# Operand turn-ahead depth in the branch projection stage (`branches`)

A Trainium2 kernel in raw Bass, reviewed for correctness before it was run.

## The reference

~~~python
import jax, jax.numpy as jnp
from jax import lax
import numpy as np
D_MODEL = 1024
BATCH = 1
SEQ = 1024
DEPTH = 1
DEC_BATCH = 1
DEC_SEQ = 32
PAST_LEN = 256
CHUNK = 64
N_HEADS_ATT = 16
HEAD_DIM = 64
ATT_WIDTH = N_HEADS_ATT * HEAD_DIM
ATT_SCALE = HEAD_DIM ** -0.5
Q_BLOCK = 128
SSM_EXPAND = 2
D_INNER = SSM_EXPAND * D_MODEL
SSM_HEAD_DIM = 64
N_HEADS_SSM = D_INNER // SSM_HEAD_DIM
N_GROUPS = 8
D_STATE = 128
CONV_W = 4
CONV_DIM = D_INNER + 2 * N_GROUPS * D_STATE
D_FF = 4 * D_MODEL
D_PROJ = 3 * ATT_WIDTH + N_HEADS_ATT + D_INNER + CONV_DIM + N_HEADS_SSM + 2 * D_MODEL
EPS = 1e-6
kernel_name = 'fox_ssd_hybrid_stream_step'
def _rmsnorm(x, w):
    xf = x.astype(jnp.float32)
    y = xf * lax.rsqrt(jnp.mean(xf * xf, axis=-1, keepdims=True) + EPS)
    return (y * w.astype(jnp.float32)).astype(x.dtype)
def _split_proj(proj):
    sizes = (ATT_WIDTH, ATT_WIDTH, ATT_WIDTH, N_HEADS_ATT, D_INNER, CONV_DIM, N_HEADS_SSM, D_MODEL, D_MODEL)
    parts = []
    start = 0
    for s in sizes:
        parts.append(proj[..., start:start + s])
        start += s
    return parts
def _fox_attend(q, cq, qpos, k, v, ck, kpos):
    s = jnp.einsum('bqhd,bkhd->bhqk', q, k, preferred_element_type=jnp.float32) * ATT_SCALE
    bias = jnp.swapaxes(cq, 1, 2)[:, :, :, None] - jnp.swapaxes(ck, 1, 2)[:, :, None, :]
    mask = kpos[None, :] <= qpos[:, None]
    s = jnp.where(mask, s + bias, -jnp.inf)
    p = jax.nn.softmax(s, axis=-1)
    return jnp.einsum('bhqk,bkhd->bqhd', p.astype(v.dtype), v)
def _fox_prompt(q, k, v, logf):
    b, T, H, d = q.shape
    c = jnp.cumsum(logf, axis=1)
    pos = jnp.arange(T)
    nb = T // Q_BLOCK
    qs = q.reshape(b, nb, Q_BLOCK, H, d).swapaxes(0, 1)
    cs = c.reshape(b, nb, Q_BLOCK, H).swapaxes(0, 1)
    ps = pos.reshape(nb, Q_BLOCK)
    def blk(args):
        qb, cb, pb = args
        return _fox_attend(qb, cb, pb, k, v, c, pos)
    o = lax.map(blk, (qs, cs, ps))
    return o.swapaxes(0, 1).reshape(b, T, H, d)
def _causal_conv(xbc, conv_past, conv_w, conv_b):
    T = xbc.shape[1]
    xin = jnp.concatenate([conv_past.astype(xbc.dtype), xbc], axis=1)
    out = conv_b
    for i in range(CONV_W):
        out = out + xin[:, i:i + T] * conv_w[i]
    return jax.nn.silu(out), xin[:, T:]
def _ssd(x, dt, A, Bm, Cm, h0):
    b, T, H, P = x.shape
    G, N = Bm.shape[2], Bm.shape[3]
    R = H // G
    L = min(CHUNK, T)
    nc = T // L
    f32 = jnp.float32
    xc = x.astype(f32).reshape(b, nc, L, G, R, P)
    dtc = dt.astype(f32).reshape(b, nc, L, G, R)
    Bc = Bm.astype(f32).reshape(b, nc, L, G, N)
    Cc = Cm.astype(f32).reshape(b, nc, L, G, N)
    acum = jnp.cumsum(dtc * A.astype(f32).reshape(G, R), axis=2)
    tri = jnp.tril(jnp.ones((L, L), dtype=bool))[:, :, None, None]
    seg = acum[:, :, :, None] - acum[:, :, None, :]
    decay = jnp.exp(jnp.where(tri, seg, -jnp.inf))
    cb = jnp.einsum('bclgn,bcsgn->bclsg', Cc, Bc)
    m = cb[..., None] * decay * dtc[:, :, None]
    y_diag = jnp.einsum('bclsgr,bcsgrp->bclgrp', m, xc)
    w_state = jnp.exp(acum[:, :, -1:] - acum) * dtc
    states = jnp.einsum('bclgn,bclgrp->bcgrpn', Bc, xc * w_state[..., None])
    chunk_decay = jnp.exp(acum[:, :, -1])
    def step(h, inp):
        dec, st = inp
        return h * dec[..., None, None] + st, h
    h_last, h_prev = lax.scan(step, h0.astype(f32).reshape(b, G, R, P, N),
                              (jnp.moveaxis(chunk_decay, 1, 0), jnp.moveaxis(states, 1, 0)))
    h_prev = jnp.moveaxis(h_prev, 0, 1)
    y_off = jnp.einsum('bclgn,bcgrpn->bclgrp', Cc, h_prev) * jnp.exp(acum)[..., None]
    y = (y_diag + y_off).reshape(b, T, H, P)
    return y, h_last.reshape(b, H, P, N)
def _layer(x, past, params):
    (norm1_w, w_in, b_f, q_norm_w, k_norm_w, conv_w, conv_b, dt_bias, A_log, D_skip,
     ssm_norm_w, w_pa, w_pb, w_out, norm2_w, w_up, w_down) = params
    f32 = jnp.float32
    b, T, _ = x.shape
    xn = _rmsnorm(x, norm1_w)
    proj = xn @ w_in
    q, k, v, f_raw, z, xbc, dt_raw, g_att, g_ssm = _split_proj(proj)
    q = _rmsnorm(q.reshape(b, T, N_HEADS_ATT, HEAD_DIM), q_norm_w)
    k = _rmsnorm(k.reshape(b, T, N_HEADS_ATT, HEAD_DIM), k_norm_w)
    v = v.reshape(b, T, N_HEADS_ATT, HEAD_DIM)
    logf = jax.nn.log_sigmoid(f_raw.astype(f32) + b_f.astype(f32))
    if past is None:
        att = _fox_prompt(q, k, v, logf)
        conv_past = jnp.zeros((b, CONV_W - 1, CONV_DIM), x.dtype)
        h0 = jnp.zeros((b, N_HEADS_SSM, SSM_HEAD_DIM, D_STATE), f32)
    else:
        k_past, v_past, logf_past, conv_past, h0 = past
        n_past = k_past.shape[1]
        k_all = jnp.concatenate([k_past.astype(k.dtype), k], axis=1)
        v_all = jnp.concatenate([v_past.astype(v.dtype), v], axis=1)
        c_all = jnp.cumsum(jnp.concatenate([logf_past.astype(f32), logf], axis=1), axis=1)
        att = _fox_attend(q, c_all[:, n_past:], n_past + jnp.arange(T), k_all, v_all, c_all,
                          jnp.arange(n_past + T))
    xbc_c, conv_new = _causal_conv(xbc, conv_past, conv_w, conv_b)
    xs = xbc_c[..., :D_INNER]
    Bm = xbc_c[..., D_INNER:D_INNER + N_GROUPS * D_STATE].reshape(b, T, N_GROUPS, D_STATE)
    Cm = xbc_c[..., D_INNER + N_GROUPS * D_STATE:].reshape(b, T, N_GROUPS, D_STATE)
    dt = jax.nn.softplus(dt_raw.astype(f32) + dt_bias.astype(f32))
    A = -jnp.exp(A_log.astype(f32))
    xh = xs.reshape(b, T, N_HEADS_SSM, SSM_HEAD_DIM)
    y, h_new = _ssd(xh, dt, A, Bm, Cm, h0)
    y = y + xh.astype(f32) * D_skip.astype(f32)[:, None]
    y = y.reshape(b, T, D_INNER) * jax.nn.silu(z.astype(f32))
    yg = y.reshape(b, T, N_GROUPS, D_INNER // N_GROUPS)
    yg = yg * lax.rsqrt(jnp.mean(yg * yg, axis=-1, keepdims=True) + EPS)
    y_ssm = (yg.reshape(b, T, D_INNER) * ssm_norm_w.astype(f32)).astype(x.dtype)
    merged = (jax.nn.sigmoid(g_att) * (att.reshape(b, T, ATT_WIDTH) @ w_pa)
              + jax.nn.sigmoid(g_ssm) * (y_ssm @ w_pb))
    x = x + merged @ w_out
    h = _rmsnorm(x, norm2_w)
    x = x + jnp.square(jax.nn.relu(h @ w_up)) @ w_down
    new_state = (k, v, logf.astype(x.dtype), conv_new, h_new.astype(x.dtype))
    return x, new_state
def _stack(states, i):
    return jnp.stack([s[i] for s in states], axis=0)
def setup_inputs(seed: int = 0) -> dict:
    key = jax.random.key(seed)
    ks = jax.random.split(key, 32)
    f32 = jnp.float32
    def nrm(k, shape, scale):
        return jax.random.normal(k, shape, f32) * scale
    dt0 = jnp.exp(jax.random.uniform(ks[16], (DEPTH, N_HEADS_SSM), f32, np.log(1e-3), np.log(1e-1)))
    return {
        'x_prompt': nrm(ks[0], (BATCH, SEQ, D_MODEL), 1.0),
        'x_sample': nrm(ks[1], (DEC_BATCH, DEC_SEQ, D_MODEL), 1.0),
        'cache_k': nrm(ks[2], (DEPTH, DEC_BATCH, PAST_LEN, N_HEADS_ATT, HEAD_DIM), 1.0),
        'cache_v': nrm(ks[3], (DEPTH, DEC_BATCH, PAST_LEN, N_HEADS_ATT, HEAD_DIM), 1.0),
        'cache_logf': jax.nn.log_sigmoid(3.0 + nrm(ks[4], (DEPTH, DEC_BATCH, PAST_LEN, N_HEADS_ATT), 0.5)),
        'state_conv': nrm(ks[5], (DEPTH, DEC_BATCH, CONV_W - 1, CONV_DIM), 1.0),
        'state_ssm': nrm(ks[6], (DEPTH, DEC_BATCH, N_HEADS_SSM, SSM_HEAD_DIM, D_STATE), 0.1),
        'norm1_w': 1.0 + nrm(ks[7], (DEPTH, D_MODEL), 0.02),
        'w_in': nrm(ks[8], (DEPTH, D_MODEL, D_PROJ), D_MODEL ** -0.5),
        'b_f': 3.0 + nrm(ks[9], (DEPTH, N_HEADS_ATT), 0.3),
        'q_norm_w': 1.0 + nrm(ks[10], (DEPTH, HEAD_DIM), 0.02),
        'k_norm_w': 1.0 + nrm(ks[11], (DEPTH, HEAD_DIM), 0.02),
        'conv_w': nrm(ks[12], (DEPTH, CONV_W, CONV_DIM), 0.5),
        'conv_b': nrm(ks[13], (DEPTH, CONV_DIM), 0.02),
        'dt_bias': dt0 + jnp.log(-jnp.expm1(-dt0)),
        'A_log': jnp.log(jax.random.uniform(ks[14], (DEPTH, N_HEADS_SSM), f32, 1.0, 16.0)),
        'D_skip': 1.0 + nrm(ks[15], (DEPTH, N_HEADS_SSM), 0.1),
        'ssm_norm_w': 1.0 + nrm(ks[17], (DEPTH, D_INNER), 0.02),
        'w_pa': nrm(ks[18], (DEPTH, ATT_WIDTH, D_MODEL), ATT_WIDTH ** -0.5),
        'w_pb': nrm(ks[19], (DEPTH, D_INNER, D_MODEL), D_INNER ** -0.5),
        'w_out': nrm(ks[20], (DEPTH, D_MODEL, D_MODEL), D_MODEL ** -0.5),
        'norm2_w': 1.0 + nrm(ks[21], (DEPTH, D_MODEL), 0.02),
        'w_up': nrm(ks[22], (DEPTH, D_MODEL, D_FF), D_MODEL ** -0.5),
        'w_down': nrm(ks[23], (DEPTH, D_FF, D_MODEL), D_FF ** -0.5),
    }
def reference(x_prompt, x_sample, cache_k, cache_v, cache_logf, state_conv, state_ssm,
              norm1_w, w_in, b_f, q_norm_w, k_norm_w, conv_w, conv_b, dt_bias, A_log, D_skip,
              ssm_norm_w, w_pa, w_pb, w_out, norm2_w, w_up, w_down):
    yp = x_prompt
    ys = x_sample
    states_p = []
    states_s = []
    for l in range(DEPTH):
        params = (norm1_w[l], w_in[l], b_f[l], q_norm_w[l], k_norm_w[l], conv_w[l], conv_b[l],
                  dt_bias[l], A_log[l], D_skip[l], ssm_norm_w[l], w_pa[l], w_pb[l], w_out[l],
                  norm2_w[l], w_up[l], w_down[l])
        yp, st_p = _layer(yp, None, params)
        ys, st_s = _layer(ys, (cache_k[l], cache_v[l], cache_logf[l], state_conv[l], state_ssm[l]), params)
        states_p.append(st_p)
        states_s.append(st_s)
    k_prompt = _stack(states_p, 0)
    v_prompt = _stack(states_p, 1)
    logf_prompt = _stack(states_p, 2)
    conv_prompt = _stack(states_p, 3)
    ssm_prompt = _stack(states_p, 4)
    k_sample = _stack(states_s, 0)
    v_sample = _stack(states_s, 1)
    logf_sample = _stack(states_s, 2)
    conv_sample = _stack(states_s, 3)
    ssm_sample = _stack(states_s, 4)
    return (yp, ys, k_prompt, v_prompt, logf_prompt, conv_prompt, ssm_prompt,
            k_sample, v_sample, logf_sample, conv_sample, ssm_sample)
_drawn_inputs = setup_inputs
def setup_inputs(seed=0):
    import zlib
    import numpy as np
    out = dict(_drawn_inputs(seed))
    spreads = {}
    factors = {'cache_logf': 64.0,
     'q_norm_w': 25.447,
     'k_norm_w': 7.646,
     'ssm_norm_w': 5.325,
     'norm2_w': 3.241}
    for name, (base, spread) in spreads.items():
        noise = np.random.default_rng([zlib.crc32(name.encode()), seed]).standard_normal(out[name].shape)
        drawn = base * np.exp(spread * noise) if base else spread * noise
        out[name] = __import__('jax').numpy.asarray(drawn.astype(out[name].dtype))
    for name, factor in factors.items():
        out[name] = (out[name] * factor).astype(out[name].dtype)
    return out
~~~

## The kernel before

This version passed the check below.

Parts that the change does not touch are left out, as marked.

~~~python
from contextlib import ExitStack
import numpy as np
import concourse.bass as bass
from concourse import mybir
F32 = mybir.dt.float32
F32R = mybir.dt.float32r
BF16 = mybir.dt.bfloat16
ALU = mybir.AluOpType
ACT = mybir.ActivationFunctionType
AX = mybir.AxisListType
P = 128
D = 1024
KB = D // P
TP = 1024
TS = 32
PAST = 256
T = TP + TS
NT = TP // P
TW = (NT + 1) * P
TT = T // 3
H = 16
HD = 64
DI = 2048
HS = 32
G = 8
N = 128
GH = HS // G
GW = DI // G
CW = 4
CD = DI + 2 * G * N
FF = 4 * D
KEYS = TP + PAST + TS
FS = 512
EPS = 1e-6
NEG = -1e30
C_Q, C_K, C_V, C_F = 0, D, 2 * D, 3 * D
C_Z = C_F + H
C_X = C_Z + DI
C_B = C_X + DI
C_C = C_B + G * N
C_DT = C_X + CD
C_GA = C_DT + HS
DPROJ = C_GA + 2 * D
PW = 256
# ... lines 45 to 55 left out
class Core:
    def __init__(self, nc, ctx):
        self.nc, self.ctx = nc, ctx
        self.banks = ctx.enter_context(nc.psum_tensor("banks", [P, 8, 512], F32))
        self.ident = ctx.enter_context(nc.sbuf_tensor("ident", [P, P], F32))
        self.identb = ctx.enter_context(nc.sbuf_tensor("identb", [P, P], BF16))
        self.maskb = ctx.enter_context(nc.sbuf_tensor("maskb", [P, P], BF16))
        self.maskT = ctx.enter_context(nc.sbuf_tensor("maskT", [P, P], F32))
        self.raw = ctx.enter_context(nc.sbuf_tensor("w_raw", [P, KB * PW], F32))
        self.whi = [ctx.enter_context(nc.sbuf_tensor(f"w_hi{b}", [P, KB * PW], F32R)) for b in range(2)]
        self.wlo = [ctx.enter_context(nc.sbuf_tensor(f"w_lo{b}", [P, KB * PW], F32R)) for b in range(2)]
        self.passed = ctx.enter_context(nc.semaphore("passed"))
    def semaphores(self, ctx, tag):
# ... lines 69 to 73 left out
        def new(name):
            held.append(self.nc.alloc_semaphore(f"{tag}_{name}"))
# ... lines 76 to 102 left out
def norm_split(core, tag, srcs, hi, lo, norm_w, following):
    nc = core.nc
    AHEAD = 2
    with ExitStack() as ctx:
        sb = lambda n, s, dt=F32: ctx.enter_context(nc.sbuf_tensor(f"{tag}_{n}", s, dt))
# ... lines 108 to 354 left out
class HeadNormTm:
    HEADS = PW // HD
    GROUPS = 5
    CACHED = 4
    B_TURNED = 4
# ... lines 360 to 525 left out
class Decays:
    FR, DR = slice(0, H), slice(32, 32 + HS)
    R = 64
    TURNS = 39
    def __init__(self, core, sb, sem, hi, lo, w_in, b_f, dt_bias, a_log, cache_logf, logf_to, q_bias, k_bias, acum_d, keep):
        self.core, self.nc, self.hi, self.lo = core, core.nc, hi, lo
        self.srcs, self.logf_to, self.bias_to, self.acum_d, self.keep = (w_in, b_f, dt_bias, a_log, cache_logf), logf_to, (q_bias, k_bias), acum_d, keep
        R = self.R
# ... lines 534 to 704 left out
def project_qkv(core, hi, lo, w_in, norm_weights, k_to, v_to, q_ops, k_ops, cache_k, *decay_args):
    nc = core.nc
    with ExitStack() as ctx:
        sb = lambda n, s, dt=F32: ctx.enter_context(nc.sbuf_tensor(f"qkv_{n}", s, dt))
# ... lines 709 to 762 left out
class SiluTm:
    RING = 2
# ... lines 765 to 838 left out
class ConvFm:
    W = CW - 1 + TP + CW - 1 + TS
    RUN = CW - 1 + TP + CW - 1
    L = W - CW + 1
    NB = CD // P
# ... lines 844 to 858 left out
    def start_sp(self, sp):
        w, b, state = self.params
        NB = self.NB
# ... lines 862 to 887 left out
    def act(self, act, i, n):
        s, NB = self.stream, self.NB
        copy = s.nc.scalar.activation
        for k, m in self.ended(n - 4):
            B = (i * self.per + k) * 2 + m
# ... lines 893 to 895 left out
        for k, t in s.mine(self, n):
            m, r = t // 3, t % 3
            B = (i * self.per + k) * 2 + m
# ... lines 899 to 904 left out
            if r < 2:
                copy(xs[:, CW - 1 + r * TT:CW - 1 + (r + 1) * TT], bank, ACT.Copy).then_inc(s.free, 1)
                continue
            own = TP - 2 * TT
            for st, end in ((0, own), (1, TT)):
                copy(self.tails[:, st, :, bass.ds(B, 1)].rearrange("p j o -> p (j o)"), bank[:, end - CW + 1:end], ACT.Copy).then_inc(self.copied, 1)
            copy(xs[:, CW - 1 + 2 * TT:CW - 1 + TP], bank[:, 0:own], ACT.Copy).then_inc(self.copied, 1)
            copy(xs[:, self.RUN:self.W], bank[:, own:TT], ACT.Copy).then_inc(s.free, 1)
    def dve(self, dve, i, n):
        s, NB, L = self.stream, self.NB, self.L
        for lag, taps in ((1, (0, 1)), (2, (2,)), (3, (3,))):
            for k, m in self.ended(n - lag):
                B = (i * self.per + k) * 2 + m
                co, xs = self.co[m][:], self.xs[m]
                if lag == 1:
                    dve.wait_ge(self.copied, 4 * B + 4)
                    s.wait_free(dve, i, n - 1)
                    dve.wait_ge(self.stored[m], 32 * (i * self.per + k + 1))
                step = Chain(dve, self.chain)
                step.enter(B + 2, 4)
                step.n = taps[0]
                for j in taps:
                    if j == 0:
                        step(s.nc.vector.tensor_scalar(co, xs[:, 0:L], self.taps[:, bass.ds(B, 1)], self.past[:, bass.ds(B + (CW - 1) * NB, 1)],
                                                       ALU.mult, ALU.add))
                    else:
                        step(s.nc.vector.scalar_tensor_tensor(out=co, in0=xs[:, j:j + L], scalar=self.taps[:, bass.ds(B + j * NB, 1)], in1=co,
                                                              op0=ALU.mult, op1=ALU.add))
        for k, m in self.ended(n - 5):
            B = (i * self.per + k) * 2 + m
            dve.wait_ge(self.tanhed, B + 1)
            s.nc.vector.scalar_tensor_tensor(out=self.co[m][:], in0=self.tanh[:], scalar=1.0, in1=self.co[m][:],
                                             op0=ALU.add, op1=ALU.mult).then_inc(self.made, 1)
    def sp(self, sp, i, n):
        for k, m in self.ended(n - 5):
            B = (i * self.per + k) * 2 + m
            self.stream.core.hold(sp, self.made, B + 2)
            rows = bass.ds(B * P, P)
            sp.dma_start(self.to[rows, 0:TP], self.co[m][:, 0:TP]).then_inc(self.stored[m], 16)
            sp.dma_start(self.to[rows, TP:T], self.co[m][:, self.RUN - CW + 1:self.L]).then_inc(self.stored[m], 16)
    def finish_pe(self, pe, bank):
        s = self.stream
        last = max(n for n in range(s.slots) if s.mine(self, n))
        s.wait_free(pe, s.rounds - 1, last)
        pe.wait_ge(self.copied, 4 * self.NB)
        rows = (CW - 1) * self.NB
        for st in range(2):
            ins = s.nc.tensor.transpose(bank[0:rows, 256 + st * P:256 + (st + 1) * P], self.tails[:, st, :, :].rearrange("p j m -> p (j m)"), s.core.ident[:])
        ins.then_inc(self.tails_turned, 1)
    def finish_act(self, act, bank):
        rows = (CW - 1) * self.NB
        act.wait_ge(self.tails_turned, 1)
        for st in range(2):
            self.stream.nc.scalar.activation(self.rows[st][0:rows, :], bank[0:rows, 256 + st * P:256 + (st + 1) * P], ACT.Copy).then_inc(self.tails_copied, 1)
    def store_tails(self, sp):
        rows = (CW - 1) * self.NB
        sp.wait_ge(self.tails_copied, 2)
        for st in range(2):
            sp.dma_start(self.tails_to[st].rearrange("j (m p) -> (j m) p", p=P), self.rows[st][0:rows, :]).then_inc(self.tails_out, 16)
    def finish(self, sp):
        sp.wait_ge(self.tails_out, 32)
        for m in range(2):
            sp.wait_ge(self.stored[m], 32 * (self.stream.rounds * self.per + 1))
def rows_of(t):
    return P if t < NT else TS
class MergeFm:
    def __init__(self, sb, sem, gates, merged):
        self.gates, self.merged = gates, merged
        self.g = [sb(f"g{j}", [P, TT]) for j in range(4)]
        self.tmp = [sb(f"tmp{j}", [P, TT]) for j in range(2)]
        self.g_loaded = [sem(f"g_loaded{j}") for j in range(4)]
        self.gated = sem("gated")
    def part(self, k, t):
        return 2 * (k % 4) + t % 2, slice(t // 2 * TT, (t // 2 + 1) * TT)
    def load_gate(self, sp, n):
        for k, t in self.stream.mine(self, n):
            v = k * 6 + t
            if v >= 4:
                sp.wait_ge(self.gated, v - 3)
            blk, cols = self.part(k, t)
            sp.dma_start(self.g[v % 4][:], self.gates[0 if k < 4 else 1][blk * P:(blk + 1) * P, cols]).then_inc(self.g_loaded[v % 4], 16)
    def start_sp(self, sp):
        pass
    def start_act(self, act):
        pass
    def start_dve(self, dve):
        pass
    def sp(self, sp, i, n):
        self.load_gate(sp, n + 2)
    def act(self, act, i, n):
        pass
    def dve(self, dve, i, n):
        s = self.stream
        v = s.nc.vector
        for k, t in s.mine(self, n):
            blk, cols = self.part(k, t)
            out, bank = self.merged[:, blk, cols], s.bank(n, P, TT)
            s.wait_full(dve, 0, n)
            u = k * 6 + t
            tmp, g = self.tmp[n % 2][:], self.g[u % 4][:]
            dve.wait_ge(self.g_loaded[u % 4], 16 * (u // 4 + 1))
            if k < 4:
                v.scalar_tensor_tensor(out=out, in0=g, scalar=1.0, in1=bank, op0=ALU.add, op1=ALU.mult).then_inc(s.free, 1)
                s.wait_free(dve, 0, n)
                dve.sem_inc(self.gated, 1)
                continue
            dve.wait_ge(self.gated, u)
            v.scalar_tensor_tensor(out=tmp, in0=g, scalar=1.0, in1=bank, op0=ALU.add, op1=ALU.mult).then_inc(s.free, 1)
            s.wait_free(dve, 0, n)
            v.tensor_tensor(out, out, tmp, ALU.add).then_inc(self.gated, 1)
class ResidualTm:
    def __init__(self, sb, sem, x2, x_srcs, to):
        self.x2, self.srcs, self.to = x2, x_srcs, to
        self.ss = sb("ss", [P, NT + 1, D // PW])
        self.junk = sb("junk", [P, PW])
        self.x_loaded = [sem(f"x_loaded{t}") for t in range(NT + 1)]
        self.squared, self.stored = sem("squared"), sem("x2_stored")
    def load_x(self, sp):
        for r in range(NT + 1):
            sp.dma_start(self.x2[0:rows_of(r), r, :], self.srcs[1] if r == NT else self.srcs[0][r * P:(r + 1) * P, :]).then_inc(self.x_loaded[r], 16)
    def start_sp(self, sp):
        pass
    def start_act(self, act):
        pass
    def start_dve(self, dve):
        pass
    def sp(self, sp, i, n):
        s = self.stream
        for k, t in s.mine(self, n):
            if k == D // PW - 1:
                s.wait_free(sp, 0, n)
                sp.dma_start(self.to[1] if t == NT else self.to[0][t * P:(t + 1) * P, :], self.x2[0:rows_of(t), t, :]).then_inc(self.stored, 16)
    def act(self, act, i, n):
        s = self.stream
        for k, t in s.mine(self, n):
            m = rows_of(t)
            s.wait_free(act, 0, n)
            if k + t:
                act.wait_ge(self.squared, k * (NT + 1) + t)
            s.nc.scalar.activation(self.junk[0:m, :], self.x2[0:m, t, k * PW:(k + 1) * PW], ACT.Square,
                                   accum_out=self.ss[0:m, t, k:k + 1]).then_inc(self.squared, 1)
    def dve(self, dve, i, n):
        s = self.stream
        for k, t in s.mine(self, n):
            x = self.x2[0:rows_of(t), t, k * PW:(k + 1) * PW]
            if k == 0:
                dve.wait_ge(self.x_loaded[t], 16)
            s.wait_full(dve, 0, n)
            s.nc.vector.scalar_tensor_tensor(out=x, in0=s.bank(n, rows_of(t), PW), scalar=0.5, in1=x, op0=ALU.mult, op1=ALU.add).then_inc(s.free, 1)
class Handover:
    ROWS, YR = 3, 3
    def __init__(self, core, ctx, gate_d, y_d, att_d, norm_w, state_to):
        self.core, self.nc = core, core.nc
        sb = lambda n, s, dt=F32: ctx.enter_context(core.nc.sbuf_tensor(f"hand_{n}", s, dt, side="right"))
        sem = core.semaphores(ctx, "hand")
        self.y_d, self.att_d, self.norm_w, self.state_to = y_d, att_d, norm_w, state_to
        self.rows = [sb(f"rows{j}", [P, D]) for j in range(self.ROWS)]
        self.wb = sb("wb", [P, 2 * D])
        self.Y = [sb(f"Y{j}", [P, GW]) for j in range(self.YR)]
        self.st_out = [sb(f"st_out{b}", [P, 2, N]) for b in range(2)]
        self.gates = TanhFm(sb, sem, 2, gate_d)
        self.rows_loaded = [sem(f"rows_loaded{j}") for j in range(self.ROWS)]
        self.w_loaded, self.st_stored = sem("w_loaded"), sem("st_stored")
        self.y_stored = [sem(f"y_stored{j}") for j in range(self.YR)]
    def blocks(self, u):
        n = rows_of(u)
        return self.rows[u % self.ROWS][:, 0:KB * n].rearrange("p (k n) -> p k n", k=KB)
    def load_rows(self, sp, u):
        j, s, t = u % self.ROWS, u // (NT + 1), u % (NT + 1)
        tokens = slice(t * P, t * P + rows_of(t))
        if s == 0:
            sp.dma_start(self.blocks(u), self.att_d[:, tokens].rearrange("(k p) t -> p k t", p=P)).then_inc(self.rows_loaded[j], 16)
        else:
            sp.dma_start(self.rows[j][0:rows_of(t), :], self.y_d[tokens, (s - 1) * D:s * D]).then_inc(self.rows_loaded[j], 16)
    def load_weights(self, sp):
        sp.dma_start(self.wb[:], self.norm_w.to_broadcast([P, 2 * D])).then_inc(self.w_loaded, 16)
    def wait_gates(self, sp):
        self.gates.finish(sp)
    def wait_y(self, sp):
        for j in range(self.YR):
            sp.wait_ge(self.y_stored[j], 16 * (G * (NT + 1) // self.YR))
    def wait_states(self, sp):
        sp.wait_ge(self.st_stored, 32 * G)
def branches(core, handed, rms, gates, w_pa, w_pb, merged, following):
    nc = core.nc
    ST = NT + 1
    with ExitStack() as ctx:
        sb = lambda n, s, dt=F32: ctx.enter_context(nc.sbuf_tensor(f"br_{n}", s, dt))
        sem = core.semaphores(ctx, "br")
        op_hi, op_lo = sb("operand_hi", [P, KB, T], F32R), sb("operand_lo", [P, KB, T], F32R)
        rows, loaded, wb, w_loaded = handed.rows, handed.rows_loaded, handed.wb, handed.w_loaded
        merge = MergeFm(sb, sem, gates, merged)
        matrices = [w_pa, w_pb[0:D, :], w_pb[D:2 * D, :]]
        panels = [(False, lambda i, s=s, k=k: matrices[s][:, k * PW:(k + 1) * PW], merge, 4 * s + k) for s in range(3) for k in range(4)]
        stream = merge.stream = Stream(core, "tiles", sb, sem, op_hi, op_lo, panels, 1, (0, 1, 2, 3), following)
        stream.by_range = True
        scaled, turned, t_hi, t_lo = sem("scaled"), sem("turned"), sem("turned_hi"), sem("turned_lo")
        meaned, rooted, inverted = sem("meaned"), sem("rooted"), sem("inverted")
        block = ctx.enter_context(nc.Block())
        SPAN = 24
        HEAD = 5
        def turn_at(n):
            s, t = n // SPAN, n % SPAN
            if s < 3 and t < ST - HEAD:
                return s * ST + HEAD + t
            if s < 2 and t >= SPAN - HEAD:
                return (s + 1) * ST + t - (SPAN - HEAD)
            return None
        def halves(u):
            t = u % ST
            n = rows_of(t)
            return [(2 * u + half, slice(4 * half, 4 * half + 4), slice(t * P, t * P + n),
                     core.banks[:, 4 + (2 * u + half) % 4, 0:4 * n].rearrange("p (k n) -> p k n", k=4)) for half in range(2)]
        OPENING = 3
        opening = [(u, half) for half in range(2) for u in range(OPENING)]
        def split_at(u):
            return opening.index((u, 1)) + 1 if u < OPENING else 2 * u + 2
        @block.sync
        def _(sp):
            def load_rows(u):
                if u is None:
                    return
                if u == ST:
                    handed.wait_y(sp)
                if u - handed.ROWS < ST:
                    sp.wait_ge(t_lo, split_at(u - handed.ROWS))
                else:
                    sp.wait_ge(turned, 2 * (u - 2 - ST))
                handed.load_rows(sp, u)
            for u in range(handed.ROWS, HEAD + 2):
                if u == 2 * handed.ROWS:
                    stream.load(sp, 0, 1)
                load_rows(u)
            handed.wait_gates(sp)
            for n in range(2):
                merge.load_gate(sp, n)
            handed.load_weights(sp)
            handed.wait_states(sp)
            for n in range(stream.slots):
                load_rows(turn_at(n + 2))
                stream.sp(sp, 0, n, True)
        @block.tensor
        def _(pe):
            def turn(u):
                if u < ST:
                    return
                n = rows_of(u % ST)
                pe.wait_ge(scaled, u - ST + 1)
                for i, blocks, _, _ in halves(u):
                    if i >= 2 * ST + 4:
                        core.hold(pe, t_lo, i - 3)
                    for k in range(4):
                        kb = blocks.start + k
                        ins = nc.tensor.transpose(core.banks[:, 4 + i % 4, k * n:(k + 1) * n], rows[u % 3][0:n, kb * P:(kb + 1) * P], core.ident[0:n, 0:n])
                    ins.then_inc(turned, 1)
            for n in range(stream.slots):
                s, t = n // SPAN, n % SPAN
                if n == 0:
                    for half in range(2):
                        pe.wait_ge(t_lo, OPENING * (half + 1))
                        stream.pe_part(pe, 0, n, half, 2)
                else:
                    if t < 6:
                        end = min((t // 2 + 1) * TT, T)
                        pe.wait_ge(t_lo, 2 * (s * ST + (end + P - 1) // P))
                    stream.pe(pe, 0, n)
                if turn_at(n) is not None:
                    turn(turn_at(n))
        @block.scalar
        def _(act):
            def make_hi(u):
                if u < ST:
                    act.wait_ge(loaded[u % 3], 16 * (u // 3 + 1))
                for i, blocks, cols, bank in halves(u):
                    if u < ST:
                        bank = handed.blocks(u)[:, blocks, :]
                    else:
                        act.wait_ge(turned, i - 2 * ST + 1)
                    nc.scalar.activation(op_hi[:, blocks, cols], bank, ACT.Copy).then_inc(t_hi, 1)
            act.sem_inc(stream.hi_made, 4)
            for u, half in opening:
                if half == 0:
                    act.wait_ge(loaded[u], 16)
                _, blocks, cols, _ = halves(u)[half]
                nc.scalar.activation(op_hi[:, blocks, cols], handed.blocks(u)[:, blocks, :], ACT.Copy).then_inc(t_hi, 1)
            for u in range(OPENING, HEAD):
                make_hi(u)
            act.wait_ge(meaned, 1)
            nc.scalar.activation(rms[:], rms[:], ACT.Sqrt).then_inc(rooted, 1)
            for n in range(stream.slots):
                stream.act(act, 0, n, True)
                if turn_at(n) is not None:
                    make_hi(turn_at(n))
        @block.vector
        def _(dve):
            def scale(u):
                s, t = u // ST, u % ST
                n, r = rows_of(t), rows[u % 3]
                if s == 0:
                    return
                if u == ST:
                    dve.wait_ge(w_loaded, 16)
                    dve.wait_ge(inverted, 1)
                dve.wait_ge(loaded[u % 3], 16 * (u // 3 + 1))
                for g in range(D // GW):
                    cols, c = slice(g * GW, (g + 1) * GW), (s - 1) * (D // GW) + g
                    ins = nc.vector.scalar_tensor_tensor(out=r[0:n, cols], in0=r[0:n, cols], scalar=rms[0:n, t, c:c + 1],
                                                         in1=wb[0:n, c * GW:(c + 1) * GW], op0=ALU.mult, op1=ALU.mult)
                ins.then_inc(scaled, 1)
            def make_lo(u):
                for i, blocks, cols, bank in halves(u):
                    if u < ST:
                        bank = handed.blocks(u)[:, blocks, :]
                    dve.wait_ge(t_hi, i + 1)
                    nc.vector.tensor_tensor(op_lo[:, blocks, cols], bank, op_hi[:, blocks, cols].bitcast(F32), ALU.subtract).then_inc(t_lo, 1)
            dve.sem_inc(stream.free, len(stream.banks))
            dve.sem_inc(stream.lo_made, 4)
            for x, (u, half) in enumerate(opening):
                _, blocks, cols, _ = halves(u)[half]
                dve.wait_ge(t_hi, x + 1)
                nc.vector.tensor_tensor(op_lo[:, blocks, cols], handed.blocks(u)[:, blocks, :], op_hi[:, blocks, cols].bitcast(F32),
                                        ALU.subtract).then_inc(t_lo, 1)
            nc.vector.tensor_scalar(rms[:], rms[:], 1.0 / GW, 4 * EPS, ALU.mult, ALU.add).then_inc(meaned, 1)
            for u in range(OPENING, HEAD):
                make_lo(u)
            dve.wait_ge(rooted, 1)
            nc.vector.reciprocal(rms[:], rms[:]).then_inc(inverted, 1)
            for n in range(stream.slots):
                if turn_at(n + 1) is not None:
                    scale(turn_at(n + 1))
                stream.dve(dve, 0, n, True)
                if turn_at(n) is not None:
                    make_lo(turn_at(n))
def out_norm(core, merged, w_out, x_srcs, x2_to, norm2_w, hi, lo, following):
    nc = core.nc
    ST = NT + 1
    with ExitStack() as ctx:
        sb = lambda n, s, dt=F32: ctx.enter_context(nc.sbuf_tensor(f"out_{n}", s, dt))
        sem = core.semaphores(ctx, "out")
        x2 = sb("x2", [P, ST, D])
        rows = [sb(f"rows{j}", [P, D]) for j in range(3)]
        wb, ms = sb("wb", [P, D]), sb("ms", [P, ST])
        residual = ResidualTm(sb, sem, x2, x_srcs, x2_to)
        panels = [(True, lambda i, k=k: w_out[:, k * PW:(k + 1) * PW], residual, k) for k in range(4)]
        stream = residual.stream = Stream(core, "tiles", sb, sem, hi, lo, panels, 1, (0, 1, 2, 3), following)
        w_loaded, scaled, turned, t_hi, t_lo = sem("w_loaded"), sem("scaled"), sem("turned"), sem("turned_hi"), sem("turned_lo")
        padded, meaned, rooted, inverted = sem("padded"), sem("meaned"), sem("rooted"), sem("inverted")
        m_hi, m_lo = sem("merged_hi"), sem("merged_lo")
        block = ctx.enter_context(nc.Block())
        LAST = stream.slots - ST
        LAG = 3
        END = stream.slots + LAG
        def turn_at(n):
            return n - LAST - LAG if LAST + LAG <= n < END else None
        def halves(t):
            n = rows_of(t)
            return [(2 * t + half, slice(4 * half, 4 * half + 4), slice(t * P, t * P + n),
                     core.banks[:, 4 + (2 * t + half) % 4, 0:4 * n].rearrange("p (k n) -> p k n", k=4)) for half in range(2)]
        cuts = (0, P, 2 * P, 4 * P, 6 * P, T)
        pieces = [slice(a, b) for a, b in zip(cuts, cuts[1:])]
        @block.sync
        def _(sp):
            residual.load_x(sp)
            sp.dma_start(wb[:], norm2_w.to_broadcast([P, D])).then_inc(w_loaded, 16)
            stream.load(sp, 0, 1)
            for n in range(stream.slots):
                stream.sp(sp, 0, n, True)
            sp.wait_ge(residual.stored, 16 * ST)
        @block.tensor
        def _(pe):
            for n in range(END):
                if n < ST:
                    pe.wait_ge(m_lo, next((j for j, end in enumerate(cuts) if end >= (n + 1) * P), len(pieces)))
                if n == ST - 1:
                    pe.wait_ge(padded, 2)
                if n < stream.slots:
                    stream.pe(pe, 0, n)
                t = turn_at(n)
                if t is None:
                    continue
                m = rows_of(t)
                pe.wait_ge(scaled, t + 1)
                for i, blocks, _, _ in halves(t):
                    if i >= 4:
                        core.hold(pe, t_lo, i - 3)
                    for k in range(4):
                        kb = blocks.start + k
                        ins = nc.tensor.transpose(core.banks[:, 4 + i % 4, k * m:(k + 1) * m], rows[t % 3][0:m, kb * P:(kb + 1) * P], core.ident[0:m, 0:m])
                    ins.then_inc(turned, 1)
        @block.scalar
        def _(act):
            act.sem_inc(stream.hi_made, 4)
            for r in pieces:
                nc.scalar.activation(hi[:, :, r], merged[:, :, r], ACT.Copy).then_inc(m_hi, 1)
            for n in range(END):
                if n < stream.slots:
                    stream.act(act, 0, n, True)
                t = turn_at(n)
                if t is not None:
                    for i, blocks, cols, bank in halves(t):
                        act.wait_ge(turned, i + 1)
# ... lines 1306 to 1348 left out
def mlp(core, hi, lo, acc, w_up, w_down, x2_prompt, x2_running, y_prompt, y_running):
    nc = core.nc
    FB = FS // P
    NB = 6
    UP, DOWN = 6, 12
    PER = 2 * UP + 2 * DOWN
    start_of = [0, UP, 2 * UP, 2 * UP + DOWN]
    SLICES = FF // FS
    with ExitStack() as ctx:
        sb = lambda n, s, dt=F32: ctx.enter_context(nc.sbuf_tensor(f"mlp_{n}", s, dt))
# ... lines 1359 to 1369 left out
        ST = NT + 1
        SUMS, OWN, SPARE = 2 * ST, 7, 2
# ... lines 1372 to 1391 left out
        LAST_THIRD = (1, 4, 8)
# ... lines 1393 to 1399 left out
        TAIL = range(ST + LAST_THIRD[1] + 1, 2 * ST)
# ... lines 1401 to 1457 left out
        def _(dve):
# ... lines 1459 to 1468 left out
            STEPS = 2 * UP
# ... lines 1470 to 1547 left out
def attention_z_xbc(core, hi, lo, w_in, z_d, xbc_d, conv, q_ops, k_ops, q_bias, k_bias, v_prompt, v_running, cache_v,
                    att_d):
    nc = core.nc
    AUG = 4
    KX = HD + AUG
    ST = NT + 1
    HR = 4
    ROUNDS = H // HR
    E = H * ST
    UN = NT // 2 + 1
    U = H * UN
    LASTU = UN - 1
    SAMPLE = PAST + TS
    SCALE = HD ** -0.5
# ... lines 1562 to 1564 left out
    NG = first_group[UN]
    K0, QA, K1, QB, KS = range(5)
    B_SCORES, B_TURNED, B_OUT, B_TILES = 0, 2, 5, (4, 6, 7)
    with ExitStack() as ctx:
        sb = lambda n, s, dt=F32: ctx.enter_context(nc.sbuf_tensor(f"att_{n}", s, dt))
        sem = core.semaphores(ctx, f"att")
        two = lambda n, s, dt=F32: [sb(f"{n}{b}", s, dt) for b in range(2)]
        XP, ZP = CD // PW // ROUNDS, DI // PW // ROUNDS
# ... lines 1573 to 1581 left out
        OR = 2
# ... lines 1583 to 1606 left out
        PARTS = 3
        FIRST = 3
# ... lines 1609 to 1944 left out
def ssd_gates(core, hi, lo, w_in, following, handed, xbc_d, z_d, acum_d, state_in, d_skip, rms, keep):
    nc = core.nc
    NC = NT + 1
    E = G * NC
    dt_tm, acum_tm, w_tm, ea_tm, cdec = keep
    with ExitStack() as ctx:
        sb = lambda n, s, dt=F32: ctx.enter_context(nc.sbuf_tensor(f"ssd_{n}", s, dt))
# ... lines 1952 to 1955 left out
        ZR, YR = 4, handed.YR
# ... lines 1957 to 1965 left out
        L = two("L", [P, GH, P])
        M = two("M", [P, GH, P])
# ... lines 1968 to 1976 left out
        PARTS, FIRST, GAP = 3, 2, 24
# ... lines 1978 to 1988 left out
        LAST = tile(total // PARTS - 1)
# ... lines 1990 to 1999 left out
        IN_AT, OUT_AT, STORE_AT = NT - 2, 1, 3
# ... lines 2001 to 2006 left out
        B_TURN, B_STATE = 0, 3
# ... lines 2008 to 2315 left out
def hybrid_layer(nc, I, O):
    scratch = lambda n, s: nc.dram_tensor(f"scratch_{n}", s, F32, kind="Internal").ap()
# ... lines 2318 to 2333 left out
    with ExitStack() as ctx:
        core = Core(nc, ctx)
        constants(core)
        rms = ctx.enter_context(nc.sbuf_tensor("rms", [P, NT + 1, G], F32))
        hand_ctx = ctx.enter_context(ExitStack())
        with ExitStack() as keep_ctx:
            keep = [keep_ctx.enter_context(nc.sbuf_tensor(f"keep_{n}", s, F32)) for n, s in
                    (("dt", [P, NT + 1, HS]), ("acum", [P, NT + 1, HS]), ("w", [P, NT + 1, HS]), ("ea", [P, NT + 1, HS]), ("cdec", [P, HS, NT + 1]))]
            with ExitStack() as x_ctx:
                hi = x_ctx.enter_context(nc.sbuf_tensor("xn_hi", [P, KB, TW], F32R))
                lo = x_ctx.enter_context(nc.sbuf_tensor("xn_lo", [P, KB, TW], F32R))
# ... lines 2345 to 2356 left out
        merged = ctx.enter_context(nc.sbuf_tensor("merged", [P, KB, T], F32))
        branches(core, handed, rms, (ga_d, gs_d), I["w_pa"][0], I["w_pb"][0], merged, I["w_out"][0][:, 0:PW])
        hand_ctx.close()
        hi = ctx.enter_context(nc.sbuf_tensor("h_hi", [P, KB, TW], F32R))
        lo = ctx.enter_context(nc.sbuf_tensor("h_lo", [P, KB, TW], F32R))
# ... lines 2362 to 2364 left out
_INS = ["x_prompt", "x_sample", "cache_k", "cache_v", "cache_logf", "state_conv", "state_ssm", "norm1_w", "w_in", "b_f",
        "q_norm_w", "k_norm_w", "conv_w", "conv_b", "dt_bias", "A_log", "D_skip", "ssm_norm_w", "w_pa", "w_pb", "w_out",
        "norm2_w", "w_up", "w_down"]
_OUTS = [("y_prompt", (1, TP, D)), ("y_sample", (1, TS, D)),
# ... lines 2369 to 2372 left out
def kernel(**inputs):
# ... lines 2374 to 2377 left out
    I = {n: nc.dram_tensor(f"in_{n}", arrays[f"in_{n}"].shape, F32, kind="ExternalInput").ap() for n in _INS}
    O = {n: nc.dram_tensor(f"out_{n}", s, F32, kind="ExternalOutput").ap() for n, s in _OUTS}
# ... lines 2380 to 2383 left out
~~~

## The change

The branch stage streams twelve weight panels against an operand that is rebuilt for each of three sources: attention, then the two halves of the SSD output. The change raises `HEAD` from 5 to 6, so six of the nine blocks of each source are prepared ahead instead of five. The first source has six blocks split by ACT and DVE before their slot loops. Each later source starts its turns one slot earlier in the preceding span, leaving three blocks for the start of its own span.

~~~diff
--- before.py
+++ after.py
@@ -1101,9 +1101,9 @@
         scaled, turned, t_hi, t_lo = sem("scaled"), sem("turned"), sem("turned_hi"), sem("turned_lo")
         meaned, rooted, inverted = sem("meaned"), sem("rooted"), sem("inverted")
         block = ctx.enter_context(nc.Block())
         SPAN = 24
-        HEAD = 5
+        HEAD = 6
         def turn_at(n):
             s, t = n // SPAN, n % SPAN
             if s < 3 and t < ST - HEAD:
                 return s * ST + HEAD + t
~~~

## The check

The check is the build for the chip, then a run in the instruction-level simulator with its race detector on. The run must end, and the outputs must be finite and agree with the reference within bounds. The ways it can end:

A. it passes
B. a data race: two accesses to the same memory (SBUF, PSUM or DRAM) that nothing orders, a PSUM bank conflict among them
C. a semaphore race: a wait that different increments can meet, or an increment or clear that is not ordered with a wait and can change what the wait sees
D. deadlock or hang: instructions wait on each other for ever, whether the build finds the cycle, the simulator stops, or the run times out
E. NaN or inf turns up in an output or on the way
F. wrong values: finite, but they differ from the reference by more than the check allows
G. a read of memory that was never written or still holds another tile's data, or an access out of bounds
H. the build refuses the kernel: no space, an operand or instruction that the hardware rules do not allow, or a check of the builder such as low-precision accumulation
I. the chip stops the program with an error

## The review, before the run

**Schedule.** ST is 9, SPAN is 24 and there are 72 slots. With `HEAD = 6`, `turn_at` gives units 6–8 at slots 0–2, 9–14 at 18–23, 15–17 at 24–26, 18–23 at 42–47 and 24–26 at 48–50. Every unit after the six opening ones appears exactly once.

**op_hi / op_lo, the greatest risk.** There is one copy of each operand, and all three sources share it. The next source's blocks are written over it while the last panel of the current span still reads it. `MergeFm.part` gives `blk = 2 * (k % 4) + t % 2` and column range `t // 2`, so two neighbouring slots read each 352-column range:
- slots 18 and 19 read columns 0:352;
- slots 20 and 21 read 352:704;
- slots 22 and 23 read 704:1056.

The only guard against overwriting is PE program order. PE runs `stream.pe(pe, 0, n)` and then `turn(turn_at(n))`. ACT waits on `turned` before it writes `op_hi[:, blocks, cols]`, and DVE follows on `t_hi` to write `op_lo`. So a write made for slot n is ordered after the matmuls of slot n, and not after those of slot n+1.

Old placement (unit 9 at slot 19):
- Unit 9 (0:128) followed slot 19, the last reader of range 0.
- Unit 11 (256:384) followed slot 21, the last reader of range 1.
- Every block was safe.

New placement:
- Unit 9 (0:128) is turned after slot 18. Slot 19 still reads 0:352. ACT can write as soon as `turned >= 1`, while PE goes straight on to slot 19.
- Unit 10 (128:256) after slot 19 is safe.
- Unit 11 (256:384) after slot 20 overlaps 352:384, which slot 21 still reads.
- Units 12, 13 and 14 (384:512, 512:640, 640:768) after slots 21, 22 and 23 are safe.

The same two conflicts recur at slots 42/43 and 44/45.

No other wait closes them. PE's `t_lo` wait ahead of `stream.pe` applies only for `t < 6`. The output bank of slot 19 waits on the DVE evacuation of slot 15. `stream.act` and `stream.dve` for slot 18 belong to that slot or to weight panels, and the visible code has no wait on slot 19. DVE's `make_lo(9)` comes after slot 18's bank is evacuated, which says nothing about slot 19. The read by PE and the writes by ACT and DVE are therefore unordered. If the write wins, slot 19 multiplies a `w_pa` panel by SSD data.

**Start of a span.** Slot t=2 needs `t_lo` of 2·(9s+6), and those six units are ready. Slot t=4 needs all nine, and the last is turned at t=2. Units 15–17 (768:1056) follow slot 23, the last reader of that range. Safe.

**Row ring.** The prologue loads units 3–7 and the slot loop continues at unit 8 through `turn_at(n + 2)`. Unit 7 waits for `split_at(4)` = 10 and unit 8 for `split_at(5)` = 12. Unit 12 waits for `turned >= 2`, which unit 9 supplies. No load is skipped or doubled, and no reuse is early.

**Deadlock.** ACT and DVE prepare units 3–5 before the slot loop, and only loads, `t_hi` and `t_lo` feed them. `scale(9)` at slot 17 needs `loaded[0] >= 64`; SP issues that load at its slot 16. No cycle found.

**PSUM.** Turns use banks 4–7 and the stream uses 0–3. `core.hold(pe, t_lo, i - 3)` still covers reuse after four halves.

**Shapes and numerics.** Unchanged. No unwritten operand column is read.

The least trusted place is the turn at slot t=18 of the first two spans, with t=20 next. The happens-before violation should be reported before any value comparison.

Chances: A 4%, B 88%, C 1%, D 2%, E 0%, F 4%, G 1%, H 0%, I 0%.

Forecast: B.

## The result

The version failed with a data race.

~~~text
RaceCondition: Single-core race (core 0)
WRITE(br_operand_hi) without proper synchronization with prior op READ(br_operand_hi) which is PE instruction #11102, but this WRITE is only synchronized with PE instructions through #11093.
Prior Instruction I-25377 :  PE Matmult out=[dt.float32@banks_set+1536:[[4096, 128], [1, 352]]] in=[dt.float32r@br_operand_hi_set+1056:[[8448, 128], [1, 352]], dt.float32r@w_lo1_set+384:[[2048, 128], [1, 128]]] start_tensor_calc=False stop_tensor_calc=False tile_size=(128, 128) tile_position=(0, 0) 
Current Instruction I-26987 : ACT Activation wait:S[br_turned]>=1 out=[dt.float32r@br_operand_hi_set:[[8448, 128], [1056, 4], [1, 128]]] in=[dt.float32@banks_set+3072:[[4096, 128], [1, 512]], 0, 1, 0] func=ActivationFunctionType.Copy  update:S[br_turned_hi]++1
~~~

## The repair

A later version passed the same check. Against the failing version:

~~~diff
--- before.py
+++ after.py
@@ -1096,23 +1096,24 @@
         merge = MergeFm(sb, sem, gates, merged)
         matrices = [w_pa, w_pb[0:D, :], w_pb[D:2 * D, :]]
         panels = [(False, lambda i, s=s, k=k: matrices[s][:, k * PW:(k + 1) * PW], merge, 4 * s + k) for s in range(3) for k in range(4)]
         stream = merge.stream = Stream(core, "tiles", sb, sem, op_hi, op_lo, panels, 1, (0, 1, 2, 3), following)
         stream.by_range = True
         scaled, turned, t_hi, t_lo = sem("scaled"), sem("turned"), sem("turned_hi"), sem("turned_lo")
         meaned, rooted, inverted = sem("meaned"), sem("rooted"), sem("inverted")
         block = ctx.enter_context(nc.Block())
         SPAN = 24
-        HEAD = 6
+        HEAD, HEAD0 = 5, 6
         def turn_at(n):
             s, t = n // SPAN, n % SPAN
-            if s < 3 and t < ST - HEAD:
-                return s * ST + HEAD + t
+            head = HEAD if s else HEAD0
+            if s < 3 and t < ST - head:
+                return s * ST + head + t
             if s < 2 and t >= SPAN - HEAD:
                 return (s + 1) * ST + t - (SPAN - HEAD)
             return None
         def halves(u):
             t = u % ST
             n = rows_of(t)
             return [(2 * u + half, slice(4 * half, 4 * half + 4), slice(t * P, t * P + n),
                      core.banks[:, 4 + (2 * u + half) % 4, 0:4 * n].rearrange("p (k n) -> p k n", k=4)) for half in range(2)]
         OPENING = 3
@@ -1125,19 +1126,19 @@
                 if u is None:
                     return
                 if u == ST:
                     handed.wait_y(sp)
                 if u - handed.ROWS < ST:
                     sp.wait_ge(t_lo, split_at(u - handed.ROWS))
                 else:
                     sp.wait_ge(turned, 2 * (u - 2 - ST))
                 handed.load_rows(sp, u)
-            for u in range(handed.ROWS, HEAD + 2):
+            for u in range(handed.ROWS, HEAD0 + 2):
                 if u == 2 * handed.ROWS:
                     stream.load(sp, 0, 1)
                 load_rows(u)
             handed.wait_gates(sp)
             for n in range(2):
                 merge.load_gate(sp, n)
             handed.load_weights(sp)
             handed.wait_states(sp)
             for n in range(stream.slots):
@@ -1181,19 +1182,19 @@
                     else:
                         act.wait_ge(turned, i - 2 * ST + 1)
                     nc.scalar.activation(op_hi[:, blocks, cols], bank, ACT.Copy).then_inc(t_hi, 1)
             act.sem_inc(stream.hi_made, 4)
             for u, half in opening:
                 if half == 0:
                     act.wait_ge(loaded[u], 16)
                 _, blocks, cols, _ = halves(u)[half]
                 nc.scalar.activation(op_hi[:, blocks, cols], handed.blocks(u)[:, blocks, :], ACT.Copy).then_inc(t_hi, 1)
-            for u in range(OPENING, HEAD):
+            for u in range(OPENING, HEAD0):
                 make_hi(u)
             act.wait_ge(meaned, 1)
             nc.scalar.activation(rms[:], rms[:], ACT.Sqrt).then_inc(rooted, 1)
             for n in range(stream.slots):
                 stream.act(act, 0, n, True)
                 if turn_at(n) is not None:
                     make_hi(turn_at(n))
         @block.vector
         def _(dve):
@@ -1219,19 +1220,19 @@
                     nc.vector.tensor_tensor(op_lo[:, blocks, cols], bank, op_hi[:, blocks, cols].bitcast(F32), ALU.subtract).then_inc(t_lo, 1)
             dve.sem_inc(stream.free, len(stream.banks))
             dve.sem_inc(stream.lo_made, 4)
             for x, (u, half) in enumerate(opening):
                 _, blocks, cols, _ = halves(u)[half]
                 dve.wait_ge(t_hi, x + 1)
                 nc.vector.tensor_tensor(op_lo[:, blocks, cols], handed.blocks(u)[:, blocks, :], op_hi[:, blocks, cols].bitcast(F32),
                                         ALU.subtract).then_inc(t_lo, 1)
             nc.vector.tensor_scalar(rms[:], rms[:], 1.0 / GW, 4 * EPS, ALU.mult, ALU.add).then_inc(meaned, 1)
-            for u in range(OPENING, HEAD):
+            for u in range(OPENING, HEAD0):
                 make_lo(u)
             dve.wait_ge(rooted, 1)
             nc.vector.reciprocal(rms[:], rms[:]).then_inc(inverted, 1)
             for n in range(stream.slots):
                 if turn_at(n + 1) is not None:
                     scale(turn_at(n + 1))
                 stream.dve(dve, 0, n, True)
                 if turn_at(n) is not None:
                     make_lo(turn_at(n))
~~~

## Which parts matter

Each of these was run through the same check:

- only the part of the repair at lines 1105 to 1109 (from `HEAD = 6`) of the failing version: deadlocked ("DeadlockException: Deadlock detected! / simulate(): machine quiescent with 14 timeline(s) still parked — deadlock: /   core 0 I-24662: parked on SemWait { wait: SyncWait { sync_type: semaphore, id: 125, ant_name: Some("br_turned_lo"), wait_mode: sem_ge_imm, wait_value: Some(12), wait_reg: None }, receive_overhead_ns: 0 }")
- the repair without its part at lines 1134 to 1134 (from `for u in range(handed.ROWS, HEAD + 2):`) of the failing version: deadlocked ("DeadlockException: Deadlock detected! / simulate(): machine quiescent with 14 timeline(s) still parked — deadlock: /   core 0 I-24670: parked on SemWait { wait: SyncWait { sync_type: semaphore, id: 119, ant_name: Some("br_tiles_wlo_made"), wait_mode: sem_ge_imm, wait_value: Some(8), wait_reg: None }, receive_overhead_ns: 0 }")
- the repair without its part at lines 1190 to 1190 (from `for u in range(OPENING, HEAD):`) of the failing version: read memory that it had not written, or went out of bounds ("RuntimeError: Attempt to read data for sbuf tensor br_operand_hi (id: 146) accessed memory that's potentially conflicting with /   - xn_hi (line 2344, ")
- the repair without its part at lines 1228 to 1228 (from `for u in range(OPENING, HEAD):`) of the failing version: read memory that it had not written, or went out of bounds ("RuntimeError: Attempt to read data for sbuf tensor br_operand_lo (id: 147) accessed memory that's potentially conflicting with /   - xn_lo (line 2345, ")

## Why

**The fault.** `HEAD` sets, among other things, two that matter here: how many blocks of the first source are made before the slot loop, and how early the next source's blocks are turned. Raising it to 6 moves the branch `t >= SPAN - HEAD` from slot 19 of a span to slot 18. All three sources share one `op_hi` and one `op_lo`, so a turn made too early overwrites columns that the current span still needs.

By `MergeFm.part`, slots 18 and 19 both read columns 0:352. With `HEAD = 6`, `turn_at(18)` is 9, and unit 9 covers columns 0:128. PE issues slot 18's matmuls, then the transposes of unit 9, then slot 19's matmuls. In `make_hi`, ACT waits only for `act.wait_ge(turned, i - 2 * ST + 1)`. For unit 9, i = 18, so the wait is for 1, and the first half's transposes satisfy it. Slot 19's matmuls come after that increment in PE's order, so it does not order them before ACT's write, and the tool found nothing else that does.

**The message agrees.**
- The write waits on `br_turned` >= 1 and reads `banks` at 3072, which is bank 6 = 4 + 18 % 4. It writes blocks 0 to 3, columns 0:128.
- The earlier read starts at 1056 in `br_operand_hi`, which is block 1, columns 0:352. The overlap is block 1, columns 0:128.
- That matmul's output is bank 3, which fits slot 19 if the four stream banks go round in order.

ACT is synchronized with PE only through #11093, and the read is #11102.

**The repair.** The part at lines 1105 to 1109 removes the race. `HEAD` is 5 again for the pre-turn branch, so unit 9 is turned after slot 19, the last reader of 0:352. Unit 11 (256:384) is turned after slot 21, the last reader of 352:704. Later sources also use 5 at the start of their spans, so unit 14 moves from slot 23 to slot 24. This is a cure: each write again follows its last reader through `turned`. `HEAD0 = 6` applies only to the first source, whose operand has no earlier reader in this stage.

The other three lines do not touch the race. They keep the value 6 that the failing version already had there, and the runs show they are needed once `HEAD` is 5 while `turn_at` starts the first source at `HEAD0 = 6`:
- **Lines 1105 to 1109 only:** unit 5 is never made and unit 7 never loaded, so `t_lo` stands at 10 before the slot loop. The wait for 12 is either SP's before loading unit 8 (first slot trip) or PE's at slot 2; the message names no engine. The holder is DVE's `make_lo(6)` at slot 0, which needs `t_hi` >= 13. ACT's `make_hi(6)` gives only 12, and its `make_hi(7)` at slot 1 waits for the missing load.
- **Without line 1134:** SP's prologue ends at unit 6 and its slot loop resumes at unit 8. ACT's `make_hi(7)` at slot 1 waits for `loaded[1]` >= 48, while units 1 and 4 give 32. ACT holds, and the reported wait for `br_tiles_wlo_made` presumably follows from that. That waiter's lines are left out.
- **Without line 1190:** `op_hi` columns 640:768 are not written, and DVE's `make_lo(5)` reads them.
- **Without line 1228:** `op_lo` columns 640:768 are not written. `make_lo(6)` then lifts `t_lo` to 12, and slot 2 may read 640:704 of them.

Setting `HEAD` back to 5 alone gives the version before, which passed.

**Not settled.** The tool stopped at one conflict. Unit 11 at slot 20, the repeats at slots 42 and 44, and the same overlap in `op_lo` follow from the code but were not reported. Whether any value would have come out wrong is not shown.

## On a chip

Harm is possible on a chip: the Trainium skill's "Trainium Architecture — The Big Picture" says that engines run in parallel and synchronize only through semaphores, and calls unsynchronized access to the same memory a real hazard. If ACT's write landed first, slot 19 would multiply a `w_pa` panel by SSD data and no error need appear. Whether the timing would let that happen is not shown.

## The review in hindsight

The review was right, in the letter and in the first conflict. The deciding step was to set each pre-turned block against the last slot that reads its columns: "Unit 9 (0:128) is turned after slot 18. Slot 19 still reads 0:352. ACT can write as soon as `turned >= 1`". The tool reported that write, with that wait value, on that buffer.

It also asked what else might order the pair. It went through PE's `t_lo` wait, the output bank of slot 19 and the evacuation of slot 18, and limited its claim to the visible code, since `Stream` is left out. The run closed that gap. Its second conflict, unit 11 against slot 21, is sound by the same arithmetic but was not reported. No real flaw shows in the steps the run could test.

## What to carry to other kernels

When a change starts refilling a single-copy buffer earlier, list for each block the last reader of its columns and check at least that the signal releasing the write comes after that reader in the reader's own order. Moving the refill by one slot can be enough to break this when two neighbouring slots read the same range. When one constant sets both an opening depth and a refill distance, split it by purpose and then follow every loop that uses it: the partial repairs here deadlocked or read unwritten memory.
